# A change to a kernel

A Trainium2 kernel in raw Bass. Each change is traced through the code before it is run; then its result is given, and at the end why.

## The inputs

From the reference program:

~~~python
D_MODEL = 1024
BATCH = 1
SEQ = 512
DEPTH = 2
HEAD_DIM = 64
N_A_LAYERS = DEPTH // 2
N_B_LAYERS = DEPTH - N_A_LAYERS
FOX_HEADS = D_MODEL // HEAD_DIM
SWA_Q_HEADS = D_MODEL // HEAD_DIM
SWA_KV_HEADS = SWA_Q_HEADS // 8
SWA_GROUP = SWA_Q_HEADS // SWA_KV_HEADS
WINDOW = 128
Q_BLOCK = 128
D_FF = 4 * D_MODEL
N_BUCKETS = 32
REL_MAX_DIST = 128
NORM_EPS = 1e-6
kernel_name = "yoco_fox_swa_sink_hybrid"
_drawn_inputs = setup_inputs
def setup_inputs(seed: int = 0) -> dict:
    key = jax.random.key(seed)
    ks = jax.random.split(key, 20)
    f32 = jnp.float32
    hw = FOX_HEADS * HEAD_DIM
    qw = SWA_Q_HEADS * HEAD_DIM
    kvw = SWA_KV_HEADS * HEAD_DIM
    def nrm(k, shape, fan_in):
        return jax.random.normal(k, shape, f32) * (fan_in ** -0.5)
    def gain(k, shape):
        return 1.0 + 0.05 * jax.random.normal(k, shape, f32)
    return {
        "x": jax.random.normal(ks[0], (BATCH, SEQ, D_MODEL), f32),
        "g_attn": gain(ks[1], (DEPTH, D_MODEL)),
        "g_mlp": gain(ks[2], (DEPTH, D_MODEL)),
        "w_in_a": nrm(ks[3], (N_A_LAYERS, D_MODEL, 3 * hw + FOX_HEADS), D_MODEL),
        "b_f": 3.0 + 0.5 * jax.random.normal(ks[4], (N_A_LAYERS, FOX_HEADS), f32),
        "gq_a": gain(ks[5], (N_A_LAYERS, HEAD_DIM)),
        "gk_a": gain(ks[6], (N_A_LAYERS, HEAD_DIM)),
        "w_out_a": nrm(ks[7], (N_A_LAYERS, hw, D_MODEL), hw),
        "g_kv": gain(ks[8], (D_MODEL,)),
        "w_kv": nrm(ks[9], (D_MODEL, 2 * kvw), D_MODEL),
        "gk_b": gain(ks[10], (HEAD_DIM,)),
        "w_q_b": nrm(ks[11], (N_B_LAYERS, D_MODEL, qw), D_MODEL),
        "gq_b": gain(ks[12], (N_B_LAYERS, HEAD_DIM)),
        "sinks": 0.5 * jax.random.normal(ks[13], (N_B_LAYERS, SWA_Q_HEADS), f32),
        "rel_bias": 0.2 * jax.random.normal(ks[14], (N_BUCKETS, SWA_Q_HEADS), f32),
        "w_out_b": nrm(ks[15], (N_B_LAYERS, qw, D_MODEL), qw),
        "w_up": nrm(ks[16], (DEPTH, D_MODEL, D_FF), D_MODEL),
        "w_down": nrm(ks[17], (DEPTH, D_FF, D_MODEL), D_FF),
    }
def setup_inputs(seed=0):
    import zlib
    import numpy as np
    out = dict(_drawn_inputs(seed))
    spreads = {}
    factors = {'gq_a': 3.57,
     'gk_a': 3.5,
     'g_kv': 5.081,
     'gk_b': 8.0,
     'gq_b': 8.0,
     'sinks': 64.0,
     'rel_bias': 3.375}
    for name, (base, spread) in spreads.items():
        noise = np.random.default_rng([zlib.crc32(name.encode()), seed]).standard_normal(out[name].shape)
        drawn = base * np.exp(spread * noise) if base else spread * noise
        out[name] = __import__('jax').numpy.asarray(drawn.astype(out[name].dtype))
    for name, factor in factors.items():
        out[name] = (out[name] * factor).astype(out[name].dtype)
    return out
~~~

## The kernel

This version passes the check below. Parts that the changes do not touch are left out, as marked.

~~~python
from contextlib import ExitStack
import numpy as np
import concourse.bass as bass
from concourse import mybir
ALU = mybir.AluOpType
ACT = mybir.ActivationFunctionType
F32 = mybir.dt.float32
F32R = mybir.dt.float32r
AX_X = mybir.AxisListType.X
P = 128
D = 1024
T = 512
HD = 64
HEADS = 16
PAIRS = HEADS // 2
F = 4 * D
KC = D // P
TB = T // P
FH = F // 2 // P
WINDOW = 128
N_BUCKETS = 32
# ... lines 22 to 24 left out
UNIT = 2048
U_V = 0
U_PAIR = 4
# ... lines 28 to 33 left out
FILL_V, FILL_ATTN0, FILL_OUT_A, FILL_MLP0, FILL_KV, FILL_Q, FILL_OUT_B, FILL_MLP1 = range(8)
GAIN = {FILL_V: 0, FILL_ATTN0: 0, FILL_Q: 1, FILL_MLP0: 2, FILL_MLP1: 3, FILL_KV: 4}
C_IDENT, C_BLK, C_OND = 0, 128, 256
C_TEMP = 384
C_ANTI, C_ONES, C_MASKA, C_MASKT, C_HOT, C_NEG = 384, 512, 640, 768, 896, 1280
C_ALL = 1664
# ... lines 40 to 60 left out
def build(nc, x, g_attn, g_mlp, w_in_a, b_f, gq_a, gk_a, w_out_a, g_kv, w_kv, gk_b,
          w_q_b, gq_b, sinks, rel_bias, w_out_b, w_up, w_down, consts, out):
    with ExitStack() as ctx:
# ... lines 64 to 75 left out
        def sem(name):
            return ctx.enter_context(nc.semaphore(name))
        hT = sb("hT", [P, KC, T])
        xn_hi = sb("xn_hi", [P, KC, T], F32R)
        xn_lo = sb("xn_lo", [P, KC, T], F32R)
        stage = sb("stage", [P, 2, UNIT])
        w_hi = sb("w_hi", [P, 2, UNIT], F32R)
        w_lo = sb("w_lo", [P, 2, UNIT], F32R)
# ... lines 84 to 86 left out
        rst = sb("rst", [P, 2, T])
# ... lines 88 to 96 left out
        gains = sb("gains", [P, 44])
        half_gains = sb("half_gains", [P, 4])
        bf = sb("bf", [P, 1])
# ... lines 100 to 102 left out
        rel = sb("rel", [P, HEADS])
        v_rst = sb("v_rst", [P, TB])
        area = cursor[0]
        KB = 1024
# ... lines 107 to 114 left out
        x_in = at("x_in", [P, TB, D], F32, area)
        ctemp = at("ctemp", [P, C_ALL - C_TEMP], F32, area + 16 * KB)
        g_in = at("g_in", [16, P], F32, area + 25 * KB)
        g_in2 = at("g_in2", [28, P], F32, area + 26 * KB)
        ext_sb = at("ext_sb", [HEADS, 384], F32, area + 46 * KB)
        v_all = at("v_all", [P, PAIRS, TB, P], F32, area)
# ... lines 121 to 126 left out
        ct = at("ct", [P, 4, T], F32, area + 46 * KB)
        diag = at("diag", [P, 2, T], F32R, area + 46 * KB)
        raw = at("raw", [P, 2, T], F32, area + 70 * KB)
        fox_sq_hi = at("fox_sq_hi", [P, T], F32R, area + 66 * KB)
        fox_sq_lo = at("fox_sq_lo", [P, T], F32R, area + 68 * KB)
        wf = at("wf", [P, KC, P], F32, area + 54 * KB)
        wf_hi = at("wf_hi", [P, KC, P], F32R, area + 58 * KB)
        wf_lo = at("wf_lo", [P, KC, P], F32R, area + 62 * KB)
        hk_hi = at("hk_hi", [P, HEADS, 2 * WINDOW], F32R, area)
        hk_lo = at("hk_lo", [P, HEADS, 2 * WINDOW], F32R, area + 16 * KB)
        v_t = at("v_t", [P, T], F32, area + 44 * KB)
        q_rst = at("q_rst", [P, T], F32, area + 32 * KB)
        swa_sq_hi = at("swa_sq_hi", [P, T], F32R, area + 40 * KB)
        swa_sq_lo = at("swa_sq_lo", [P, T], F32R, area + 42 * KB)
        q_rec = at("q_rec", [P, T], F32, area + 38 * KB)
        q_raw = at("q_raw", [P, 2, T], F32, area + 34 * KB)
        swa_p = at("swa_p", [P, 2, 896], F32, area + 48 * KB)
        swa_vx = at("swa_vx", [P, 2, TB, 192], F32, area + 55 * KB)
        q_hl = at("q_hl", [P, 2, T], F32R, area + 61 * KB)
        kd_hi = at("kd_hi", [P, 2, T], F32R, area + 65 * KB)
        kd_lo = at("kd_lo", [P, 2, T], F32R, area + 69 * KB)
        swa_diag = at("swa_diag", [P, 2, T], F32R, area + 73 * KB)
        psink = [at("psink0", [P, T], F32, sq_off + 2 * KB), at("psink1", [P, T], F32, rst_off + 2 * KB)]
        ident = kept[:, C_IDENT:C_IDENT + P]
        blk = kept[:, C_BLK:C_BLK + P]
        ones_d = kept[:, C_OND:C_OND + P]
        ps = ctx.enter_context(nc.psum_tensor("ps", [P, 8, T], F32))
# ... lines 154 to 159 stand in the diff
        landed = [sem("landed0"), sem("landed1")]
        w_hi_ready = sem("w_hi_ready")
        w_lo_ready = sem("w_lo_ready")
        w_used = sem("w_used")
        constants_ready = sem("constants_ready")
        gains_turned = sem("gains_turned")
        bias_row_made = sem("bias_row_made")
        bias_row_ready = sem("bias_row_ready")
        bias_row_stored = sem("bias_row_stored")
        hank_landed = sem("hank_landed")
        x_turned = sem("x_turned")
        h_written = sem("h_written")
        norm_squared = sem("norm_squared")
        norm_accumulated = sem("norm_accumulated")
        norm_summed = sem("norm_summed")
        norm_refined = sem("norm_refined")
# ... lines 176 to 178 left out
        xn_hi_ready = sem("xn_hi_ready")
        xn_ready = sem("xn_ready")
        v_rstd_turned = sem("v_rstd_turned")
        v_rstd_ready = sem("v_rstd_ready")
        v_chunk_used = sem("v_chunk_used")
        v_stored = sem("v_stored")
# ... lines 185 to 188 left out
        gate_scalar_step = sem("gate_scalar_step")
# ... lines 190 to 240 left out
        swa_recip_step = sem("swa_recip_step")
        swa_recip_refined = sem("swa_recip_refined")
        swa_v_ready = sem("swa_v_ready")
        swa_out_stored = sem("swa_out_stored")
        u_ready = sem("u_ready")
        r_made = sem("r_made")
        r_hi_ready = sem("r_hi_ready")
        r_lo_ready = sem("r_lo_ready")
        fin_ready = sem("fin_ready")
        fin_turned = sem("fin_turned")
        out_copied = sem("out_copied")
        out_stored = [sem("out_stored0"), sem("out_stored1")]
        def after(eng, s, count):
# ... lines 254 to 260 stand in the diff
        def _(sp):
            def slot_free(u):
                after(sp, w_lo_ready, u - 1)
            def load(u, s, src, **shape):
                slot_free(u)
                dst = stage[:, s, :].rearrange("p (k n) -> p k n", **shape)
# ... lines 267 to 279 stand in the diff
                    sp.dma_start(g_in2[0:16, :], g_mlp.rearrange("l (k p) -> (l k) p", p=P)).then_inc(small_landed, 16)
                    sp.dma_start(g_in2[16:24, :], g_kv.rearrange("(k p) -> k p", p=P)).then_inc(small_landed, 16)
                    for n, g in enumerate((gq_a[0], gk_a[0], gq_b[0], gk_b)):
                        sp.dma_start(g_in2[24 + n:25 + n, :].rearrange("o (t d) -> o t d", t=2),
                                     g[None, None, :].to_broadcast([1, 2, HD])).then_inc(small_landed, 16)
                    sp.wait_ge(wf_zero, 2)
                    sp.dma_start(bf[0:HEADS, :], b_f[0].rearrange("(h o) -> h o", o=1)).then_inc(wf_landed, 16)
                    sp.dma_start(wf[:, :, 0:HEADS], w_in[:, :, 3 * D:3 * D + HEADS]).then_inc(wf_landed, 16)
            def load_pair(i, s):
                slot_free(U_PAIR + i)
                dst = stage[:, s, :].rearrange("p (t k n) -> p t k n", t=2, k=KC)
                for t in range(2):
                    sp.dma_start(dst[:, t], w_in[:, :, bass.ds(i * P + t * D, P)]).then_inc(landed[s], 16)
            with sp.Fori(0, PAIRS // 2) as i:
                for j in range(2):
                    load_pair(2 * i + j, (U_PAIR + j) % 2)
            def load_out(which, w):
                src = w.rearrange("(k p) n -> p k n", p=P)
                with sp.Fori(0, 2) as i:
                    for j in range(2):
                        u = U_OUT[which] + j
                        load(u + 2 * i, u % 2, src[:, :, bass.ds(i * 512 + 256 * j, 256)], k=KC)
            def load_mlp(d):
                layer, half = d // 2, d % 2
                up = w_up[layer].rearrange("(k p) n -> p k n", p=P)
                with sp.Fori(0, 4) as i:
# ... lines 306 to 315 left out
            sp.wait_ge(xn_ready, KC * (FILL_OUT_A + 1))
            sp.wait_ge(bias_row_stored, 16)
            hank_src = bass.AP(ext.tensor, 0, [[1, P], [384, HEADS], [1, 2 * WINDOW]])
            sp.dma_start(hank[:], hank_src).then_inc(hank_landed, 16)
            load_mlp(1)
            load(U_KV, U_KV % 2, w_kv.rearrange("(k p) n -> p k n", p=P), k=KC)
            wq = w_q_b[0].rearrange("(k p) n -> p k n", p=P)
            for v in range(4):
                load(U_Q + v, (U_Q + v) % 2, wq[:, :, 256 * v:256 * v + 256], k=KC)
# ... lines 325 to 327 left out
            dst = out[0].rearrange("(b p) n -> p b n", p=P)
            for n in range(KC):
                sp.wait_ge(out_copied, n + 1)
                sp.dma_start(dst[:, :, n * P:(n + 1) * P], out_sb[:, n % 2]).then_inc(out_stored[n % 2], 16)
            for s in range(2):
                sp.wait_ge(out_stored[s], 16 * KC // 2)
        @block.gpsimd
        def _(pool):
            nc.gpsimd.memset(wf[:], 0.0).then_inc(wf_zero, 1)
            def low(u, s):
                pool.wait_ge(w_hi_ready, u + 1)
                for q in range(4):
                    c = slice(q * UNIT // 4, (q + 1) * UNIT // 4)
                    ins = nc.gpsimd.tensor_tensor(w_lo[:, s, c], stage[:, s, c], w_hi[:, s, c].bitcast(F32),
                                                  ALU.subtract)
                ins.then_inc(w_lo_ready, 1)
            def low_squares(lo, hi, t, ready, count, split):
                pool.wait_ge(ready, count)
# ... lines 346 to 352 stand in the diff
                fox_squares(i, 0)
                low(U_PAIR + i + 1, s)
                fox_squares(i, 1)
            fox_step(1, 0)
            with pool.Fori(1, PAIRS // 2) as t:
                fox_step(2 * t, 1)
                fox_step(2 * t + 1, 0)
            low(U_PAIR + PAIRS + 1, 1)
            with pool.Fori((U_PAIR + PAIRS + 2) // 2, (U_Q + 1) // 2) as i:
                low(2 * i, 0)
                low(2 * i + 1, 1)
            low(U_Q + 1, (U_Q + 1) % 2)
            pool.wait_ge(hankel_hi_ready, 1)
            for half in range(2):
                heads = slice(half * HEADS // 2, (half + 1) * HEADS // 2)
                nc.gpsimd.tensor_tensor(hk_lo[:, heads, :], hank[:, heads, :], hk_hi[:, heads, :].bitcast(F32),
                                        ALU.subtract).then_inc(hankel_lo_ready, 1)
                if half == 0:
                    low(U_Q + 2, (U_Q + 2) % 2)
            for j in range(PAIRS - 2):
                low_squares(swa_sq_lo, swa_sq_hi, 0, swa_squared, j + 4, swa_squares_split)
                if j % 2 == 1:
                    u = U_Q + 3 + j // 2
                    low(u, u % 2)
            u = U_Q + PAIRS // 2 + 2
            low(u, u % 2)
            assert (u + 1) % 2 == 0
            with pool.Fori((u + 1) // 2, N_UNITS // 2) as i:
                low(2 * i, 0)
                low(2 * i + 1, 1)
            low(N_UNITS - 1, 0)
        @block.scalar
        def _(act):
            def split(count, u, s):
                act.wait_ge(landed[s], 16 * count)
                after(act, w_used, u - 1)
                nc.scalar.activation(w_hi[:, s, :], stage[:, s, :], ACT.Copy).then_inc(w_hi_ready, 1)
            act.preload_act_table_set("natural_log_exp_and_others")
            act.dma_start(g_in[:], g_attn.rearrange("l (k p) -> (l k) p", p=P)).then_inc(gain_landed, 16)
            def norm_square(q, h_base, c, slot):
                act.wait_ge(h_written, h_base + c + 1)
                after(act, norm_accumulated, 9 * q + c if not (q == 0 and isinstance(c, int) and c < 2) else 0)
                src = hT[:, bass.ds(c, 1), :].rearrange("p a n -> p (a n)")
                nc.scalar.activation(sqt[:, slot, :], src, ACT.Square).then_inc(norm_squared, 1)
            def norm_rstd(q):
                act.wait_ge(norm_summed, q + 1)
                nc.scalar.activation(rst[:, 0, :], ps[:, 7, :], ACT.Ln, bias=EPS).then_inc(norm_ln_step, 1)
                act.wait_ge(norm_ln_step, 2 * q + 1)
                nc.scalar.activation(rst[:, 0, :], rst[:, 0, :], ACT.Exp, scale=-0.5).then_inc(norm_ln_step, 1)
                act.wait_ge(norm_ln_step, 2 * q + 2)
                nc.scalar.activation(sqt[:, 0, :], rst[:, 0, :], ACT.Square).then_inc(norm_rstd_ready, 1)
# ... lines 404 to 411 stand in the diff
                                         scale=gains[:, c:c + 1]).then_inc(xn_hi_ready, 1)
            def h_hi(fill, h_base, c):
                act.wait_ge(h_written, h_base + c + 1)
                src = hT[:, bass.ds(c, 1), :].rearrange("p a n -> p (a n)")
# ... lines 416 to 436 stand in the diff
            act.dma_start(ext, ext_sb[:]).then_inc(bias_row_stored, 16)
            split(2 + 2, 4, 0)
            fill_hi()
# ... lines 440 to 446 stand in the diff
            nc.scalar.activation(ct[:, 1, :], ct[:, 1, :], ACT.Exp, scale=-1.0).then_inc(gate_scalar_step, 1)
            act.wait_ge(gate_scalar_step, 3)
            nc.scalar.activation(ct[:, 1, :], ct[:, 1, :], ACT.Ln, bias=1.0).then_inc(gate_scalar_step, 1)
            def fox_square(i, t):
                if t == 0:
                    act.wait_ge(fox_q_projected, i + 1)
                else:
                    act.wait_ge(w_used, U_PAIR + i + 1)
                after(act, fox_normed, 2 * i - 1 + t)
                nc.scalar.activation(raw[:, t, :], ps[:, t, :], ACT.Copy)
                ins = nc.scalar.activation(sqt[:, t, :], ps[:, t, :], ACT.Square)
                if not (isinstance(i, int) and i == 0):
                    after(act, fox_summed, 2 * i + t)
                    ins = nc.scalar.activation(fox_sq_hi[:], ps[:, t, :], ACT.Square)
                ins.then_inc(fox_squared, 1)
            def fox_rstd(i, t):
                act.wait_ge(fox_summed, 2 * i + t + 1)
                nc.scalar.activation(rst[:, t, :], ps[:, t, :], ACT.Ln, bias=EPS).then_inc(fox_ln_step, 1)
                act.wait_ge(fox_ln_step, 4 * i + 2 * t + 1)
                nc.scalar.activation(rst[:, t, :], rst[:, t, :], ACT.Exp, scale=-0.5).then_inc(fox_ln_step, 1)
                act.wait_ge(fox_ln_step, 4 * i + 2 * t + 2)
                nc.scalar.activation(sqt[:, t, :], rst[:, t, :], ACT.Square).then_inc(fox_rstd_ready, 1)
            def fox_hi(i):
                act.wait_ge(fox_normed, 2 * i + 2)
                for e in range(2):
                    after(act, fox_scores_done, 2 * i - 1 + e)
                    own = slice(64 * e, 64 * e + 64)
                    nc.scalar.activation(qk_hi[own, :, e, :], qkn[own], ACT.Copy).then_inc(fox_hi_ready, 1)
            def fox_cross(i):
                for e in range(2):
                    own, other = slice(64 * e, 64 * e + 64), slice(64 - 64 * e, 128 - 64 * e)
                    nc.scalar.activation(qk_x[own, 0, e, :], qkn[own, 0, :], ACT.Copy)
                    nc.scalar.activation(qk_x[other, 1, e, :], qkn[own, 1, :], ACT.Copy).then_inc(fox_cross_ready, 1)
# ... lines 480 to 490 left out
            def reciprocal(dst, den, done, n):
                nc.scalar.activation(dst, den, ACT.Ln).then_inc(done, 1)
                act.wait_ge(done, 2 * n + 1)
                nc.scalar.activation(dst, dst, ACT.Exp, scale=-1.0).then_inc(done, 1)
# ... lines 495 to 519 left out
            def out_hi(which, ready, c):
                act.wait_ge(ready, 2 * c + 2)
                nc.scalar.activation(o_hi[which][:, c, :], o_t[:, c, :], ACT.Copy).then_inc(xn_hi_ready, 1)
# ... lines 523 to 633 left out
            nc.scalar.activation(hk_hi[:], hank[:], ACT.Copy).then_inc(hankel_hi_ready, 1)
# ... lines 635 to 667 left out
            for n in range(KC):
# ... lines 669 to 671 left out
                if n >= 1:
# ... lines 673 to 675 left out
                    nc.scalar.activation(out_sb[:, turn_out % 2], ps[:, 6 + turn_out % 2, :].rearrange(
                        "p (b n) -> p b n", b=TB), ACT.Copy).then_inc(out_copied, 1)
            act.wait_ge(fin_turned, KC)
            act.wait_ge(out_stored[1], 16 * (KC // 2 - 1))
            nc.scalar.activation(out_sb[:, 1], ps[:, 7, :].rearrange("p (b n) -> p b n", b=TB),
                                 ACT.Copy).then_inc(out_copied, 1)
        @block.vector
        def _(dve):
            V = nc.vector
            nc.vector.memset(bf[:], 0.0).then_inc(wf_zero, 1)
# ... lines 686 to 691 left out
            def newton(square, mean_square, y, refined, count):
                V.scalar_tensor_tensor(out=square, in0=mean_square, scalar=EPS, in1=square, op0=ALU.add,
                                       op1=ALU.mult).then_inc(refined, 1)
                dve.wait_ge(refined, count - 1)
                V.scalar_tensor_tensor(out=y, in0=square, scalar=-3.0, in1=y, op0=ALU.add,
                                       op1=ALU.mult).then_inc(refined, 1)
# ... lines 698 to 701 left out
            dve.wait_ge(gains_turned, 1)
            V.tensor_copy(gains[:, 0:16], ps[:, 7, 0:16]).then_inc(constants_ready, 1)
            acc_zero()
            def x_hat_chunk(c):
                V.scalar_tensor_tensor(out=x_hat[:, c, :], in0=hT[:, c, :], scalar=-0.5, in1=rst[:, 0, :],
                                       op0=ALU.mult, op1=ALU.mult).then_inc(xhat_ready, 1)
            def h_lo(fill, c):
                dve.wait_ge(xn_hi_ready, KC * fill + c + 1)
                one = [t[:, bass.ds(c, 1), :].rearrange("p a n -> p (a n)") for t in (hT, xn_hi, xn_lo)]
                V.scalar_tensor_tensor(out=one[2], in0=one[0], scalar=gains[:, bass.ds(8 * GAIN[fill] + c, 1)],
                                       in1=one[1].bitcast(F32), op0=ALU.mult, op1=ALU.subtract).then_inc(xn_ready, 1)
            def out_lo(which, fill, c):
                dve.wait_ge(xn_hi_ready, KC * fill + c + 1)
                V.tensor_tensor(o_lo[which][:, c, :], o_t[:, c, :], o_hi[which][:, c, :].bitcast(F32),
                                ALU.subtract).then_inc(xn_ready, 1)
            for c in range(KC):
                dve.wait_ge(x_turned, c + 1)
                V.tensor_copy(hT[:, c, :], ps[:, c, :]).then_inc(h_written, 1)
                if c >= 1:
                    h_lo(FILL_V, c - 1)
            h_lo(FILL_V, KC - 1)
            for c in range(KC):
                norm_add(0, c, c % 2)
            dve.wait_ge(bias_row_made, 1)
            V.tensor_tensor(ext_sb[:], ps[0:HEADS, 6, 0:384], ctemp[0:HEADS, C_NEG - C_TEMP:C_NEG - C_TEMP + 384],
                            ALU.add).then_inc(bias_row_ready, 1)
# ... lines 728 to 735 stand in the diff
            V.tensor_scalar(nsink[:], sinkb[:], -1.0, None, ALU.mult).then_inc(constants_ready, 1)
            dve.wait_ge(wf_landed, 32)
            V.tensor_copy(wf_hi[:], wf[:]).then_inc(wf_split, 1)
            dve.wait_ge(wf_split, 1)
            V.tensor_tensor(wf_lo[:], wf[:], wf_hi[:].bitcast(F32), ALU.subtract).then_inc(wf_split, 1)
            dve.wait_ge(ctemp_landed, 16)
            for dst, src in ((ident_r, ident), (blk_r, blk), (anti_r, C_ANTI), (ones_r, C_ONES), (maskA_r, C_MASKA), (maskT_r, C_MASKT)):
                if isinstance(src, int):
                    src = ctemp[:, src - C_TEMP:src - C_TEMP + P]
# ... lines 745 to 768 stand in the diff
                ins = V.tensor_copy(qk_hi[rows, 0, e, :].rearrange("p (b n) -> p b n", b=TB),
                                    ctemp[rows, None, C_ONES - C_TEMP:C_ONES - C_TEMP + P].to_broadcast([64, TB, P]))
            ins.then_inc(ones_ready, 1)
            dve.wait_ge(bias_row_stored, 16)
            V.memset(ct[:, 3, :], 1.0).then_inc(gate_vector_step, 1)
            dve.wait_ge(gate_scalar_step, 4)
            V.scalar_tensor_tensor(out=ct[:, 1, :], in0=ct[:, 0, :], scalar=0.0, in1=ct[:, 1, :],
                                   op0=ALU.min, op1=ALU.subtract).then_inc(gate_vector_step, 1)
            dve.wait_ge(gate_vector_step, 2)
            V.tensor_tensor_scan(out=ct[:, 2, :], data0=ct[:, 3, :], data1=ct[:, 1, :], initial=0.0,
                                 op0=ALU.mult, op1=ALU.subtract).then_inc(gate_vector_step, 1)
            dve.wait_ge(gate_vector_step, 3)
            V.tensor_copy(c_split[0:32, :], ct[0:32, 2, :]).then_inc(gate_vector_step, 1)
            dve.wait_ge(gate_vector_step, 4)
            V.tensor_tensor(c_split[32:64, :], ct[0:32, 2, :], c_split[0:32, :].bitcast(F32),
                            ALU.subtract).then_inc(gate_vector_step, 1)
            dve.wait_ge(gate_vector_step, 5)
            def fox_c(i):
                for e in range(2):
                    after(dve, fox_scores_done, 2 * i - 1 + e)
                    V.tensor_scalar(qk_hi[64 - 64 * e:128 - 64 * e, 1, e, :], c_split[:].bitcast(F32),
                                    pick[:, bass.ds(2 * i + e, 1)], None, ALU.mult).then_inc(fox_c_ready, 1)
            def fox_vx(i):
                after(dve, fox_out_done, 2 * i)
                for e in range(2):
                    src = v_all[:, bass.ds(i, 1), :, HD * e:HD * e + HD].rearrange("p a b n -> p (a b) n")
                    ins = V.tensor_copy(vx[:, :, 2 * HD * e:2 * HD * e + HD], src)
                ins.then_inc(fox_v_ready, 1)
            def fox_norm(i, t):
# ... lines 798 to 800 left out
                V.scalar_tensor_tensor(out=qkn[:, t, :], in0=raw[:, t, :], scalar=half_gains[:, t:t + 1],
                                       in1=rst[:, t, :], op0=ALU.mult, op1=ALU.mult).then_inc(fox_normed, 1)
            def fox_lo(i):
                for e in range(2):
# ... lines 805 to 807 left out
                    V.tensor_tensor(qk_x[own, 1, e, :], qkn[own, 1, :], qk_hi[own, 1, e, :].bitcast(F32),
                                    ALU.subtract).then_inc(fox_lo_ready, 1)
            def fox_max(j):
                for e in range(2):
# ... lines 812 to 819 left out
                    V.tensor_tensor(diag[:, e, :].rearrange("p (b n) -> p b n", b=TB),
                                    ident[:, None, :].to_broadcast([P, TB, P]),
                                    nm[:, e, :, None].to_broadcast([P, TB, P]), ALU.mult).then_inc(fox_diag_ready, 1)
            def reciprocal(y, den, refined, n):
# ... lines 824 to 826 left out
                V.scalar_tensor_tensor(out=y, in0=den, scalar=2.0, in1=y, op0=ALU.add, op1=ALU.mult).then_inc(refined, 1)
                dve.wait_ge(refined, 2 * n + 2)
            def fox_out(j):
                dve.wait_ge(fox_recip_step, 2 * j + 2)
                reciprocal(ct[:, 2, :], ct[:, 3, :], fox_recip_refined, j)
                for e in range(2):
                    own = slice(64 * e, 64 * e + 64)
                    dst = o_t[own, bass.ds(j, 1), :].rearrange("p a n -> p (a n)")
                    V.tensor_tensor(dst, ps[own, 4 + 3 * e, :], ct[own, 2, :], ALU.mult).then_inc(fox_out_stored, 1)
# ... lines 836 to 862 left out
            def add_chunk(bank, c):
                dst = hT[:, bass.ds(c, 1), :].rearrange("p a n -> p (a n)")
                V.tensor_tensor(dst, dst, ps[:, bank, :], ALU.add).then_inc(h_written, 1)
            def add_out(which, q, fill):
                acc_zero()
                with dve.Fori(0, 2) as t:
                    for j in range(2):
                        dve.wait_ge(w_used, U_OUT[which] + 2 * t + j + 1)
# ... lines 871 to 876 left out
            def mlp_up(d):
                scale = rst[:, 0:1, :].to_broadcast([P, 2, T])
                with dve.Fori(0, 4) as t:
                    for j in range(2):
                        i = 2 * t + j
                        dve.wait_ge(w_used, U_UP[d] + i + 1)
                        V.scalar_tensor_tensor(out=qkn[:], in0=ps[:, 2 * j:2 * j + 2, :], scalar=0.0, in1=scale,
                                               op0=ALU.max, op1=ALU.mult).then_inc(u_ready, 1)
# ... lines 885 to 914 left out
            def swa_query_raw(i):
                if i % 2 == 0:
                    dve.wait_ge(swa_q_projected, i // 2 + 1)
                else:
                    dve.wait_ge(w_used, U_Q + i // 2 + 1)
                swa_raw(i + 1, Q_BANKS[i], q_raw[:, i % 2, :])
            def swa_norm(m, raw, dst, gain):
                dve.wait_ge(swa_rstd_ready, m + 1)
                newton(sqt[:, 0, :], ps[:, 1, :], q_rst[:], swa_rstd_refined, 2 * m + 2)
                V.scalar_tensor_tensor(out=dst, in0=raw, scalar=half_gains[:, gain:gain + 1], in1=q_rst[:],
                                       op0=ALU.mult, op1=ALU.mult).then_inc(swa_normed, 1)
# ... lines 926 to 932 left out
            dve.wait_ge(w_used, U_KV + 1)
# ... lines 934 to 936 left out
            V.tensor_tensor(v_t[:], ps[:, 2, :], rst[:, 0, :], ALU.mult).then_inc(v_t_ready, 1)
# ... lines 938 to 950 left out
            for g in range(2):
                src = ps[:, 7, :].rearrange("p (b n) -> p b n", b=TB)[:, :, HD * g:HD * g + HD]
# ... lines 953 to 955 left out
            def swa_max(j):
                for e in range(2):
# ... lines 958 to 969 left out
                    V.tensor_tensor(swa_diag[:, e, :].rearrange("p (b n) -> p b n", b=TB),
                                    ident[:, None, :].to_broadcast([P, TB, P]),
                                    nm[:, e, :, None].to_broadcast([P, TB, P]), ALU.mult).then_inc(swa_diag_ready, 1)
# ... lines 973 to 978 left out
            def swa_out(j):
                dve.wait_ge(swa_recip_step, 2 * j + 2)
                reciprocal(q_rec[:], qkn[:, 1, :], swa_recip_refined, j)
                for e in range(2):
                    own = slice(64 * e, 64 * e + 64)
                    V.tensor_tensor(o_t[own, j, :], ps[own, 6 + e, :], q_rec[own, :], ALU.mult).then_inc(swa_out_stored, 1)
# ... lines 985 to 1007 left out
            for n in range(KC):
                dve.wait_ge(w_used, U_DOWN[3] + n + 1)
# ... lines 1010 to 1012 left out
        def _(pe):
            mm = nc.tensor.matmul
            def three(out_, st_hi, st_lo, mv_hi, mv_lo, start, stop):
                mm(out_, st_hi, mv_hi, start=start, stop=False)
                mm(out_, st_hi, mv_lo, start=False, stop=False)
                return mm(out_, st_lo, mv_hi, start=False, stop=stop)
            pe.wait_ge(consts_landed, 16)
            pe.wait_ge(gain_landed, 16)
            nc.tensor.transpose(ps[:, 7, 0:16], g_in[:], ident[0:16, 0:16]).then_inc(gains_turned, 1)
            for b in range(TB):
                pe.wait_ge(x_landed[b], 16)
                for c in range(KC):
                    if b == 0 and c == KC - 1:
                        pe.wait_ge(constants_ready, 1)
                    ins = nc.tensor.transpose(ps[:, c, b * P:(b + 1) * P], x_in[:, b, c * P:(c + 1) * P], ident)
                    if b == TB - 1:
                        ins.then_inc(x_turned, 1)
# ... lines 1030 to 1077 stand in the diff
                after(pe, fox_rstd_refined, 4 * i - 3 + 2 * t)
                wh = w_hi[:, s, :].rearrange("p (t k n) -> p t k n", t=2, k=KC)
                wl = w_lo[:, s, :].rearrange("p (t k n) -> p t k n", t=2, k=KC)
                for k in range(KC):
                    if k == 4 and sum_before is not None:
                        fox_sum(*sum_before)
                    ins = three(ps[:, t, :], wh[:, t, k], wl[:, t, k], xn_hi[:, k, :], xn_lo[:, k, :], k == 0, k == KC - 1)
                ins.then_inc(w_used if t else fox_q_projected, 1)
            def fox_sum(i, t):
                if isinstance(i, int) and i == 0:
                    pe.wait_ge(fox_squared, t + 1)
                    mm(ps[:, t, :], blk, sqt[:, t, :], start=True, stop=True).then_inc(fox_summed, 1)
                else:
                    pe.wait_ge(fox_squares_split, 2 * i + t - 1)
                    mm(ps[:, t, :], blk_r[:], fox_sq_hi[:], start=True, stop=False)
                    mm(ps[:, t, :], blk_r[:], fox_sq_lo[:], start=False, stop=True).then_inc(fox_summed, 1)
            def fox_max_scores(j):
                def tile(e, qb, bank, c0, start=True):
                    n = (qb + 1) * P
                    mm(ps[:, bank, c0:c0 + n], qk_hi[:, 0, e, qb * P:(qb + 1) * P], qk_hi[:, 1, e, 0:n],
# ... lines 1098 to 1108 left out
                for e in range(2):
# ... lines 1110 to 1112 left out
                    mm(ps[:, b2, P:2 * P], ident_r[:], maskA_r[:], start=False, stop=True).then_inc(fox_max_scores_done, 1)
# ... lines 1114 to 1155 left out
            def unit_d(u, s, banks, fill=None, k_waits=False, m=(xn_hi, xn_lo)):
                pe.wait_ge(w_lo_ready, u + 1)
                wh = w_hi[:, s, :].rearrange("p (k n) -> p k n", k=KC)
                wl = w_lo[:, s, :].rearrange("p (k n) -> p k n", k=KC)
                for k in range(KC):
                    if k_waits:
                        pe.wait_ge(xn_ready, KC * fill + k + 1)
# ... lines 1163 to 1165 left out
                ins.then_inc(w_used, 1)
            def out_piece(which, j, halves, steps):
                u = U_OUT[which] + j
                fill = [FILL_OUT_A, FILL_OUT_B][which]
                wh = w_hi[:, u % 2, :].rearrange("p (k n) -> p k n", k=KC)
                wl = w_lo[:, u % 2, :].rearrange("p (k n) -> p k n", k=KC)
                for k in steps:
                    pe.wait_ge(w_lo_ready, u + 1)
                    pe.wait_ge(xn_ready, KC * fill + k + 1)
# ... lines 1175 to 1177 left out
                if steps[-1] == KC - 1:
                    ins.then_inc(w_used, 1)
            def proj_out_rest(which):
                h_base = [8, 32][which]
                u = U_OUT[which]
                for j in range(2, 4):
                    pe.wait_ge(h_written, h_base + 2 * (j - 1))
                    unit_d(u + j, (u + j) % 2, 2 * (j % 2), m=(o_hi[which], o_lo[which]))
            def mlp_up(d, fill, k_waits, q=None):
                u = U_UP[d]
                if q is not None:
                    pe.wait_ge(h_written, 14 if d == 0 else 38)
# ... lines 1190 to 1198 left out
            def down_unit(u, s, bank, d=None):
                pe.wait_ge(w_lo_ready, u + 1)
                wh = w_hi[:, s, :].rearrange("p (k n) -> p k n", k=FH)
                wl = w_lo[:, s, :].rearrange("p (k n) -> p k n", k=FH)
# ... lines 1203 to 1236 left out
            wh = w_hi[:, s, :].rearrange("p (k n) -> p k n", k=KC)
            wl = w_lo[:, s, :].rearrange("p (k n) -> p k n", k=KC)
# ... lines 1239 to 1246 left out
            def swa_proj(i, k_waits=False, sum_before=None, ks=range(KC)):
# ... lines 1248 to 1254 left out
                bank = Q_BANKS[i]
                wh = w_hi[:, s, :].rearrange("p (k n) -> p k n", k=KC)
                wl = w_lo[:, s, :].rearrange("p (k n) -> p k n", k=KC)
# ... lines 1258 to 1312 left out
            def swa_pv(j):
                g = j // (PAIRS // 2)
                after(pe, swa_out_stored, 2 * j)
                for qb in range(TB):
                    pe.wait_ge(swa_probs_ready, TB * j + qb + 1)
                    for e in range(2):
                        for kb in range(max(qb - 1, 0), qb + 1):
                            src = 256 * kb + P * (qb - kb)
# ... lines 1321 to 1393 left out
~~~

## The check

Each version is built for the chip and then run in the instruction-level simulator with its race detector on. The run must end, and the outputs must be finite and agree with the reference within bounds. A version can fail by a data race, a semaphore race, a deadlock, NaN or inf, wrong values, a read of memory that it has not written, or a refusal by the build. The simulator fills memory that was never written with NaN and refuses most reads of bytes that still belong to an earlier tile. The race detector takes semaphore waits and drains, with what follows from them, as order. Queue order serves between TensorE's matmuls and transposes, except in the row-tile case below; on another engine it does not order a compute instruction's write after an earlier compute instruction's read, whatever the distance. It also counts as data races, when nothing orders them, two engines on one PSUM bank and 32-partition quadrant, reads included; two matmuls from different row tiles of one tiling mode into one bank and quadrant; and two Pool instructions in which different Q7 cores both read or both write the same 16 partitions, the cores being counted from each operand's start partition. A wait on an engine's compute instruction covers its earlier compute instructions. Most reads of SBUF or PSUM bytes last written under another tensor's name are refused, padding included.

## Change 1, to the kernel above

~~~diff
--- before.py
+++ after.py
@@ -154,6 +154,8 @@
         ext = nc.dram_tensor("ext", [HEADS, 384], F32, kind="Internal").ap()
         x_landed = [sem(f"x_landed{b}") for b in range(TB)]
         consts_landed = sem("consts_landed")
+        v_quarter_landed = [sem(f"v_quarter_landed{k}") for k in range(KC // 2 - 1)]
+        v_quarter_hi = sem("v_quarter_hi")
         ctemp_landed = sem("ctemp_landed")
         gain_landed = sem("gain_landed")
         small_landed = sem("small_landed")
@@ -254,7 +256,8 @@
             if not (isinstance(count, int) and count <= 0):
                 eng.wait_ge(s, count)
         SCORE_BANKS = ((2, 3, 4), (5, 6, 7))
-        V_BANKS = (0, 2, 4, 0)
+        V_K = KC // 2
+        V_BANKS = ((0, 1, 2, 3), (4, 5, 6, 0))
         Q_BANKS = (0, 4, 0, 0, 0, 0, 0, 0)
         block = ctx.enter_context(nc.Block())
         @block.sync
@@ -267,13 +270,16 @@
                 sp.dma_start(dst, src).then_inc(landed[s], 16)
             sp.dma_start(kept[:], consts[:, 0:C_TEMP]).then_inc(consts_landed, 16)
             w_in = w_in_a[0].rearrange("(k p) n -> p k n", p=P)
-            for v in range(4):
+            quarter_landed = v_quarter_landed + [landed[0]]
+            for b in range(TB):
+                sp.dma_start(x_in[:, b, :], x[0, b * P:(b + 1) * P, :]).then_inc(x_landed[b], 16)
+            for k in range(V_K):
+                sp.dma_start(stage[:, 0, k * T:(k + 1) * T], w_in[:, k, 2 * D:2 * D + T]).then_inc(quarter_landed[k], 16)
+            for v in range(1, 4):
                 if v == 2:
                     sp.dma_start(ctemp[:], consts[:, C_TEMP:C_ALL]).then_inc(ctemp_landed, 16)
-                load(U_V + v, (U_V + v) % 2, w_in[:, :, 2 * D + 256 * v:2 * D + 256 * v + 256], k=KC)
-                if v == 0:
-                    for b in range(TB):
-                        sp.dma_start(x_in[:, b, :], x[0, b * P:(b + 1) * P, :]).then_inc(x_landed[b], 16)
+                ch, kh = v // 2, v % 2
+                load(U_V + v, (U_V + v) % 2, w_in[:, V_K * kh:V_K * kh + V_K, 2 * D + T * ch:2 * D + T * ch + T], k=V_K)
                 if v == 1:
                     sp.dma_start(rel[0:N_BUCKETS, :], rel_bias).then_inc(small_landed, 16)
                     sp.dma_start(sinkb[:], sinks[0].partition_broadcast(P)).then_inc(small_landed, 16)
@@ -346,7 +352,16 @@
                 nc.gpsimd.tensor_tensor(lo[:], sqt[:, t, :], hi[:].bitcast(F32), ALU.subtract).then_inc(split, 1)
             def fox_squares(i, t):
                 low_squares(fox_sq_lo, fox_sq_hi, t, fox_squared, 2 * i + t + 1, fox_squares_split)
-            with pool.Fori(0, U_PAIR // 2 + 1) as i:
+            for k in range(V_K):
+                if k < V_K - 1:
+                    pool.wait_ge(v_quarter_hi, k + 1)
+                else:
+                    pool.wait_ge(w_hi_ready, U_V + 1)
+                c = slice(k * T, (k + 1) * T)
+                ins = nc.gpsimd.tensor_tensor(w_lo[:, 0, c], stage[:, 0, c], w_hi[:, 0, c].bitcast(F32), ALU.subtract)
+            ins.then_inc(w_lo_ready, 1)
+            low(U_V + 1, 1)
+            with pool.Fori(1, U_PAIR // 2 + 1) as i:
                 low(2 * i, 0)
                 low(2 * i + 1, 1)
             def fox_step(i, s):
@@ -404,8 +419,10 @@
             def fill_hi():
                 for c in range(KC):
                     act.wait_ge(xhat_ready, c + 1)
-                    if c < KC - 1:
-                        act.wait_ge(v_chunk_used, c + 1)
+                    if c < V_K:
+                        act.wait_ge(w_used, U_V + 3)
+                    elif c < KC - 1:
+                        act.wait_ge(v_chunk_used, c - V_K + 1)
                     else:
                         act.wait_ge(w_used, U_V + 4)
                     nc.scalar.activation(xn_hi[:, c, :], x_hat[:, c, :], ACT.Identity,
@@ -416,21 +433,24 @@
                 dst = xn_hi[:, bass.ds(c, 1), :].rearrange("p a n -> p (a n)")
                 nc.scalar.activation(dst, src, ACT.Identity,
                                      scale=gains[:, bass.ds(8 * GAIN[fill] + c, 1)]).then_inc(xn_hi_ready, 1)
-            split(1, 0, 0)
+            def x_hi(c):
+                h_hi(FILL_V, 0, c)
             act.wait_ge(constants_ready, 1)
-            for c in range(KC):
-                h_hi(FILL_V, 0, c)
-                if 2 <= c < 6:
-                    if c == 2:
-                        act.wait_ge(landed[1], 16)
-                    quarter = slice((c - 2) * UNIT // 4, (c - 1) * UNIT // 4)
-                    ins = nc.scalar.activation(w_hi[:, 1, quarter], stage[:, 1, quarter], ACT.Copy)
-                    if c == 5:
-                        ins.then_inc(w_hi_ready, 1)
+            for k in range(V_K):
+                x_hi(k)
+                c = slice(k * T, (k + 1) * T)
+                if k < V_K - 1:
+                    act.wait_ge(v_quarter_landed[k], 16)
+                    nc.scalar.activation(w_hi[:, 0, c], stage[:, 0, c], ACT.Copy).then_inc(v_quarter_hi, 1)
+                else:
+                    act.wait_ge(landed[0], 16)
+                    nc.scalar.activation(w_hi[:, 0, c], stage[:, 0, c], ACT.Copy).then_inc(w_hi_ready, 1)
+            for c in range(V_K, KC):
+                x_hi(c)
+            split(1, 1, 1)
             for c in range(KC):
                 norm_square(0, 0, c, c % 2)
-                if c == 3:
-                    split(2, 2, 0)
+            split(2, 2, 0)
             norm_rstd(0)
             split(2, 3, 1)
             act.wait_ge(bias_row_ready, 1)
@@ -440,7 +460,7 @@
             split(2 + 2, 5, 1)
             act.wait_ge(gate_projected, 1)
             act.wait_ge(bias_row_stored, 16)
-            nc.scalar.activation(ct[:, 0, :], ps[:, 6, :], ACT.Identity, bias=bf[:, 0:1]).then_inc(gate_scalar_step, 1)
+            nc.scalar.activation(ct[:, 0, :], ps[:, 7, :], ACT.Identity, bias=bf[:, 0:1]).then_inc(gate_scalar_step, 1)
             act.wait_ge(gate_scalar_step, 1)
             nc.scalar.activation(ct[:, 1, :], ct[:, 0, :], ACT.Abs).then_inc(gate_scalar_step, 1)
             act.wait_ge(gate_scalar_step, 2)
@@ -728,8 +748,18 @@
             norm_refine(0)
             for c in range(KC):
                 x_hat_chunk(c)
+            dve.wait_ge(v_rstd_turned, 1)
+            V.tensor_scalar(v_rst[:], ps[:, 7, 0:TB], -0.5, None, ALU.mult).then_inc(v_rstd_ready, 1)
+            dve.wait_ge(v_rstd_ready, 1)
+            def v_out(ch, b):
+                dve.wait_ge(w_used, U_V + 2 * ch + 2)
+                dst = v_all[:, 4 * ch:4 * ch + 4, b, :]
+                src = ps[:, V_BANKS[ch][b], :].rearrange("p (a n) -> p a n", a=4)
+                V.tensor_scalar(dst, src, v_rst[:, b:b + 1], None, ALU.mult).then_inc(v_stored, 1)
+            for b in range(TB):
+                v_out(0, b)
             dve.wait_ge(gains_turned, 2)
-            V.tensor_copy(gains[:, 16:44], ps[:, 6, 0:28]).then_inc(constants_ready, 1)
+            V.tensor_copy(gains[:, 16:44], ps[:, 7, 8:36]).then_inc(constants_ready, 1)
             dve.wait_ge(constants_ready, 2)
             for n, scale in enumerate((-0.5 * float(HD) ** -0.5, -0.5, 0.25 * float(HD) ** -0.5, 0.25)):
                 V.tensor_scalar(half_gains[:, n:n + 1], gains[:, 40 + n:41 + n], scale, None, ALU.mult)
@@ -745,24 +775,13 @@
                 V.tensor_copy(dst[:], src)
             V.tensor_tensor(pick[:], ident[0:64, 0:HEADS], ident[0:64, 32:32 + HEADS], ALU.add)
             V.memset(vx[:, :, HD:2 * HD], 1.0).then_inc(ones_ready, 1)
-            dve.wait_ge(v_rstd_turned, 1)
-            V.tensor_scalar(v_rst[:], ps[:, 7, 0:TB], -0.5, None, ALU.mult).then_inc(v_rstd_ready, 1)
-            dve.wait_ge(v_rstd_ready, 1)
-            def v_out(v):
-                dve.wait_ge(w_used, U_V + v + 1)
-                bank = V_BANKS[v]
-                for half in range(2):
-                    src = ps[:, bank:bank + 2, :].rearrange("p a (b n) -> p (a b) n", b=2)[:, :, half * P:(half + 1) * P]
-                    ins = V.tensor_tensor(v_all[:, 2 * v + half], src, v_rst[:, :, None].to_broadcast([P, TB, P]), ALU.mult)
-                ins.then_inc(v_stored, 1)
-            for v in range(3):
-                v_out(v)
             for c in range(KC):
                 dve.wait_ge(xn_hi_ready, KC * FILL_ATTN0 + c + 1)
                 V.scalar_tensor_tensor(out=xn_lo[:, c, :], in0=x_hat[:, c, :], scalar=gains[:, c:c + 1],
                                        in1=xn_hi[:, c, :].bitcast(F32), op0=ALU.mult, op1=ALU.subtract
                                        ).then_inc(xn_ready, 1)
-            v_out(3)
+            for b in (3, 0, 1, 2):
+                v_out(1, b)
             dve.wait_ge(xn_ready, KC * FILL_ATTN0 + KC)
             for e in range(2):
                 rows = slice(64 - 64 * e, 128 - 64 * e)
@@ -1030,48 +1049,78 @@
             def norm_sum(q):
                 pe.wait_ge(norm_accumulated, 9 * q + 9)
                 mm(ps[:, 7, :], ones_d, acc, start=True, stop=True).then_inc(norm_summed, 1)
-            pe.wait_ge(h_written, 2)
-            for v in range(4):
-                u = U_V + v
-                s = u % 2
-                pe.wait_ge(w_lo_ready, u + 1)
-                if v == 3:
+            def v_views(v):
+                s = (U_V + v) % 2
+                return [w[:, s, :].rearrange("p (k n) -> p k n", k=V_K) for w in (w_hi, w_lo)]
+            blocks = [slice(b * P, (b + 1) * P) for b in range(TB)]
+            wh, wl = v_views(0)
+            for b in range(TB):
+                pe.wait_ge(h_written, b + 1)
+                for k in range(V_K):
+                    if b == 0:
+                        pe.wait_ge(xn_hi_ready, k + 1)
+                        if k < V_K - 1:
+                            pe.wait_ge(v_quarter_hi, k + 1)
+                        else:
+                            pe.wait_ge(w_hi_ready, U_V + 1)
+                    mm(ps[:, V_BANKS[0][b], :], xn_hi[:, k, blocks[b]], wh[:, k, :], start=k == 0, stop=False)
+                for k in range(V_K):
+                    if b == 0:
+                        pe.wait_ge(xn_ready, k + 1)
+                    mm(ps[:, V_BANKS[0][b], :], xn_lo[:, k, blocks[b]], wh[:, k, :], start=False, stop=False)
+            pe.wait_ge(w_lo_ready, U_V + 1)
+            for b in range(TB):
+                for k in range(V_K):
+                    ins = mm(ps[:, V_BANKS[0][b], :], xn_hi[:, k, blocks[b]], wl[:, k, :], start=False, stop=False)
+            ins.then_inc(w_used, 1)
+            wh, wl = v_views(1)
+            pe.wait_ge(w_lo_ready, U_V + 2)
+            for b in range(TB):
+                if b == 2:
+                    pe.wait_ge(ctemp_landed, 16)
+                    pe.wait_ge(small_landed, 16 * 8)
+                    mm(ps[0:HEADS, 6, 0:384], rel[0:N_BUCKETS, :],
+                       ctemp[0:N_BUCKETS, C_HOT - C_TEMP:C_HOT - C_TEMP + 384], start=True, stop=True).then_inc(bias_row_made, 1)
+                if b == 3:
+                    norm_sum(0)
+                for k in range(V_K):
+                    if b == 0:
+                        pe.wait_ge(xn_ready, V_K + k + 1)
+                    ins = three(ps[:, V_BANKS[0][b], :], xn_hi[:, V_K + k, blocks[b]], xn_lo[:, V_K + k, blocks[b]],
+                                wh[:, k, :], wl[:, k, :], False, k == V_K - 1)
+            ins.then_inc(w_used, 1)
+            wh, wl = v_views(2)
+            pe.wait_ge(w_lo_ready, U_V + 3)
+            for b in range(TB):
+                if b == 1:
+                    pe.wait_ge(norm_refined, 2)
+                    for bb in range(TB):
+                        ins = mm(ps[:, 7, bb:bb + 1], rst[:, 0, blocks[bb]], ident[:, 0:1], start=True, stop=True)
+                    ins.then_inc(v_rstd_turned, 1)
+                    nc.tensor.transpose(ps[:, 7, 8:36], g_in2[:], ident[0:28, 0:28]).then_inc(gains_turned, 1)
+                if b == 2:
+                    pe.wait_ge(bias_row_ready, 1)
+                if b == 3:
                     pe.wait_ge(v_stored, 1)
-                wh = w_hi[:, s, :].rearrange("p (k n) -> p k n", k=KC)
-                wl = w_lo[:, s, :].rearrange("p (k n) -> p k n", k=KC)
-                for k in range(KC):
-                    if v == 0:
-                        pe.wait_ge(xn_ready, k + 1)
-                    if (v, k) == (1, 5):
-                        pe.wait_ge(ctemp_landed, 16)
-                        pe.wait_ge(small_landed, 16 * 8)
-                        mm(ps[0:HEADS, 6, 0:384], rel[0:N_BUCKETS, :],
-                           ctemp[0:N_BUCKETS, C_HOT - C_TEMP:C_HOT - C_TEMP + 384], start=True, stop=True).then_inc(bias_row_made, 1)
-                    if (v, k) == (1, 6):
-                        norm_sum(0)
-                    if (v, k) == (2, 3):
-                        pe.wait_ge(norm_refined, 2)
-                        for b in range(TB):
-                            ins = mm(ps[:, 7, b:b + 1], rst[:, 0, b * P:(b + 1) * P], ident[:, 0:1], start=True, stop=True)
-                        ins.then_inc(v_rstd_turned, 1)
-                        pe.wait_ge(bias_row_ready, 1)
-                        nc.tensor.transpose(ps[:, 6, 0:28], g_in2[:], ident[0:28, 0:28]).then_inc(gains_turned, 1)
-                    for b in range(TB):
-                        o = ps[:, V_BANKS[v] + b // 2, 256 * (b % 2):256 * (b % 2) + 256]
-                        xs = slice(b * P, (b + 1) * P)
-                        ins = three(o, xn_hi[:, k, xs], xn_lo[:, k, xs], wh[:, k, :], wl[:, k, :],
-                                    k == 0 and b % 2 == 0, k == KC - 1 and b % 2 == 1)
-                    if v == 3 and k < KC - 1:
-                        ins.then_inc(v_chunk_used, 1)
-                ins.then_inc(w_used, 1)
+                for k in range(V_K):
+                    ins = three(ps[:, V_BANKS[1][b], :], xn_hi[:, k, blocks[b]], xn_lo[:, k, blocks[b]],
+                                wh[:, k, :], wl[:, k, :], k == 0, False)
+            ins.then_inc(w_used, 1)
+            wh, wl = v_views(3)
+            pe.wait_ge(w_lo_ready, U_V + 4)
+            for k in range(V_K):
+                for b in range(TB):
+                    ins = three(ps[:, V_BANKS[1][b], :], xn_hi[:, V_K + k, blocks[b]], xn_lo[:, V_K + k, blocks[b]],
+                                wh[:, k, :], wl[:, k, :], False, k == V_K - 1)
+                ins.then_inc(v_chunk_used if k < V_K - 1 else w_used, 1)
             pe.wait_ge(wf_split, 2)
             pe.wait_ge(constants_ready, 3)
             for k in range(KC):
                 pe.wait_ge(xn_ready, KC * FILL_ATTN0 + k + 1)
-                ins = three(ps[:, 6, :], wf_hi[:, k, :], wf_lo[:, k, :], xn_hi[:, k, :], xn_lo[:, k, :],
+                ins = three(ps[:, 7, :], wf_hi[:, k, :], wf_lo[:, k, :], xn_hi[:, k, :], xn_lo[:, k, :],
                             k == 0, k == KC - 1)
             ins.then_inc(gate_projected, 1)
-            pe.wait_ge(v_stored, 4)
+            pe.wait_ge(v_stored, 2 * TB)
             def proj_pair(i, s, t, sum_before=None):
                 if t == 0:
                     pe.wait_ge(w_lo_ready, U_PAIR + i + 1)
~~~

### Trace

1. The diff, in order.
- Semaphores: adds `v_quarter_landed[0..2]` and `v_quarter_hi`.
- `V_K = 4`; `V_BANKS` becomes banks 0-3 for column half 0 and 4, 5, 6, 0 for half 1.
- Sync: x loads first, then four quarter loads into `stage[:, 0]`. Units 1-3 become a K half by 512 columns.
- Pool: unit 0 by quarters, `low(U_V + 1, 1)`, and the loop now starts at 1.
- Scalar: `fill_hi` waits, interleaved unit 0 split, `split(1, 1, 1)`, `split(2, 2, 0)` moved, gate read from bank 7.
- Vector: `v_rst` and `v_out(0, b)` move before the gains copy. The copy reads `ps[:, 7, 8:36]`. `v_out(1, b)` comes in order 3, 0, 1, 2.
- Tensor: the V projection is rewritten. The gains transpose goes to bank 7 columns 8:36, the gate to bank 7, and the last wait is `v_stored` 8.

2. Do the loads and counts on `landed` agree? `quarter_landed[3]` is `landed[0]`, so quarter 3 brings it to 16, and unit 2 brings it to 32, which `split(2, 2, 0)` waits for. Unit 1 brings `landed[1]` to 16 and unit 3 to 32, matching `split(1, 1, 1)` and `split(2, 3, 1)`. Each quarter semaphore has one DMA, so no count is shared in flight. Unit 2's load waits `w_lo_ready` 1, which Pool posts after all four quarter subtractions, each of which follows the Scalar copy. `stage` slot 0 is free.

3. Pool counts: quarters 0-2 wait `v_quarter_hi` 1, 2, 3 and quarter 3 waits `w_hi_ready` 1. The single increment gives `w_lo_ready` 1, `low(1)` gives 2, and trips i=1 and i=2 handle units 2-5. That is the old sequence 0-5. The operands are the same tensors in SBUF, which Pool may use.

4. Slot reuse: `split(2, 2, 0)` writes `w_hi` slot 0 after `w_used` 1, posted by the last matmul of unit 0. Tensor completes matmuls in order, so the hi reads and the lo reads are both finished. Pool's `w_lo` write follows `w_hi_ready` 3 and inherits that. Unit 3 waits `w_used` 2, so slot 1 is also covered.

5. First V matmuls: block b uses bank b and waits `h_written` b+1, so Vector's copy of transposed bank b is over. `xn_hi` chunk k waits `xn_hi_ready` k+1, and `xn_lo` waits `xn_ready` k+1 at b=0. Later blocks inherit these. Each bank has one `start` at k=0, and unit 1 accumulates with `start` False until k=3. Nothing else enters banks 0-3 in between, so the sums hold.

6. Unit 1: at b=0 Tensor waits `xn_ready` up to 8, which implies `h_written` 8, so banks 4-7 are drained. At b=2 the bias row goes to bank 6, and at b=3 `norm_sum` goes to bank 7. Does either close a cycle? `norm_accumulated` 9 needs Scalar squares, which follow `split(1, 1, 1)`; that waits only on the unit 1 load. The bias row needs `small_landed` 128, issued by Sync with no dependence on unit 1 being used in the printed lines. No cycle appears.

7. Unit 2: bank 4 at b=0 is free. At b=2, `pe.wait_ge(bias_row_ready, 1)` orders Vector's read of bank 6 before the V matmul there. At b=3, `v_stored` 1 orders `v_out(0, 0)` before bank 0 restarts. Meanwhile `v_out(0, 1..3)` reads banks 1-3, which Tensor does not touch.

8. Bank 7 in unit 2, at b=1. Tensor waits `norm_refined` 2, so the Newton read of `ps[:, 7, :]` and, through it, Scalar's Ln read are finished. Then four matmuls write columns 0-3, the last posting `v_rstd_turned`. The next instruction, with no wait between, is `nc.tensor.transpose(ps[:, 7, 8:36], g_in2[:], ident[0:28, 0:28]).then_inc(gains_turned, 1)`. Its output has 128 partitions, so it covers all four quadrants of bank 7.

Vector does `dve.wait_ge(v_rstd_turned, 1)` and then `V.tensor_scalar(v_rst[:], ps[:, 7, 0:TB], ...)`. Does anything put that read after the transpose? Vector's wait on `gains_turned` 2 comes only after this read and four `v_out` calls. The increment Vector saw belongs to the fourth matmul, and an increment covers earlier instructions, not the later transpose.

Does anything put it before the transpose? Tensor waits neither `v_rstd_ready` nor `v_stored` at b=1; the `v_stored` wait stands at b=3. So the Vector read and the Tensor write on bank 7 have no order. The Trainium skill's page on PSUM says two engines on the same bank and quadrant collide even at disjoint columns, and the stated check counts that as a data race. Columns 0:4 against 8:36 give no protection. In the removed code the transpose went to bank 6, behind `bias_row_ready`.

9. Could timing hide it? Vector may still be running `x_hat_chunk` when the transpose issues, so the values would likely be right. The detector takes order from waits, though, and lateness is not a wait.

10. Remaining places. `fill_hi` chunks 0-3 wait `w_used` 3, after units 0 and 2, their last readers. Chunks 4-6 wait `v_chunk_used` 1-3 and chunk 7 waits `w_used` 4; Tensor posts exactly three chunk increments and then `w_used`. The gate in bank 7 waits `constants_ready` 3, after the gains copy read it. `v_out(1, b)` waits `w_used` 4, and `v_stored` totals 8, which `pe.wait_ge(v_stored, 2 * TB)` demands before pairs reuse banks 0 and 1.

11. `v_all` layout: half `ch` covers pairs 4ch to 4ch+3, 128 columns each, and `src` is [128, 4, 128] from a 512-column bank, matching `dst`. `v_rst[:, b:b + 1]` is a legal per-partition scalar. `v_all` covers `x_in` exactly, 16 KiB; `w_used` 2 puts the x transposes before the first store. Banks 6 and 7 for later score work depend partly on unseen lines.

12. Weighing: arithmetic, counts and slots hold, and no deadlock is seen. The single fault is the bank 7 pair, the gains transpose against the `v_rst` read, unordered on every schedule. The forecast is a data race reported as a PSUM bank conflict.

Verdict before the run: it fails with a data race (chance of passing: 7 in 100).

### Result

The version failed with a data race.

~~~text
PsumBankConflict: PSUM bank conflict (core 0): DVE READ(ps) and the earlier PE WRITE(ps) both use PSUM bank 7, partitions 0-31, and nothing orders them: the earlier instruction is PE instruction #148 and engine DVE is only synchronized with PE instructions through #147.
Prior Instruction I-3993 :  PE Matmult out=[dt.float32@ps_set+3592:[[4096, 128], [1, 28]]] in=[dt.float32@kept_58_set:[[384, 28], [1, 28]], dt.float32@g_in2_86_set:[[128, 28], [1, 128]]] start_tensor_calc=True stop_tensor_calc=True is_transpose=True tile_size=(32, 128) tile_position=(0, 0)  update:S[gains_turned]++1
Current Instruction I-2251 : DVE TensorScalarPtr wait:S[v_rstd_turned]>=1 out=[dt.float32@v_rst_72_set:[[4, 128], [1, 4]]] in=[dt.float32@ps_set+3584:[[4096, 128], [1, 4]], -0.5] op0=AluOpType.mult reverse0=False op1=AluOpType.bypass reverse1=False apply_transpose=False is_tensor_scalar_addr=False is_scalar_tensor_tensor=False is_tensor_tensor_scan=False negate_second_output=False  update:S[v_rstd_ready]++1
~~~

## Trying a fix

Step 8 found this fault: PE #148 is its gains transpose into `ps[:, 7, 8:36]`, and `v_rstd_turned` covers Vector's read only through #147. A repair must order that read before the transpose; `v_rstd_ready`, which the read posts, can do so without moving banks.

~~~diff
--- before.py
+++ after.py
@@ -1098,4 +1098,5 @@
                         ins = mm(ps[:, 7, bb:bb + 1], rst[:, 0, blocks[bb]], ident[:, 0:1], start=True, stop=True)
                     ins.then_inc(v_rstd_turned, 1)
+                    pe.wait_ge(v_rstd_ready, 1)
                     nc.tensor.transpose(ps[:, 7, 8:36], g_in2[:], ident[0:28, 0:28]).then_inc(gains_turned, 1)
                 if b == 2:
~~~

The transpose now follows Vector's read of bank 7, and the gains copy follows the transpose through `gains_turned` 2. No cycle arises: the read needs only `v_rstd_turned`, posted by the matmuls before the new wait, and earlier Vector work that is complete or independent of it. The gate already waits for `constants_ready` 3. The remaining risk is a second fault hidden so far, likely in left-out users of banks 6 and 7, which seems small. Chance of passing: 88 in 100.

The patched version passed the check.

The run confirms that `pe.wait_ge(v_rstd_ready, 1)` cures the conflict and brings no deadlock; the patched version was not run on a chip. The change keeps its bank layout. Tensor gives up the overlap of the transpose and of blocks 1 and 2 of unit 2 with Vector's remaining `x_hat_chunk` calls and the `v_rst` read. Moving the transpose behind `pe.wait_ge(v_stored, 1)` at `b == 3` would also order it. Ordering the read before the transpose was not the only repair open: issued before the four matmuls, the transpose would be covered by `v_rstd_turned`, which the last of them posts.

## Why change 1 failed

The deciding rule stands in the Trainium skill's PSUM page and in the stated check: accesses by two engines to one bank and 32-partition quadrant need an order, whatever the columns. Before the change, separate banks and a wait both protected these lines: bank 6 took the transpose and bank 7 held the `v_rst` source, which Vector read only after its wait on `gains_turned` 2.

A chip can be harmed: the PSUM page reports a collision error, status 1004, and mostly wrong data for colliding reads. Whether these two accesses overlap in time on a chip was not run.

The trace in hindsight. The forecast was right. Step 8 decided it: it looked for a wait in both directions, found none, and refused the disjoint columns as protection. The message names that same pair.

Step 9's remark on timing was a guess. The patched version's pass settles, for the simulator, step 11's doubt about later score work in banks 6 and 7 that rested on unseen lines. The trace named no second fault, and none showed.

To carry over. When a PSUM access moves into a bank that another engine also uses, check that waits or drains, or what follows from them, put every two accesses by different engines to one bank and quadrant, reads included, in an order. A wait covers the posting engine's instructions only up to the one that posts the count. Disjoint columns give no order.
